# A change to a kernel

A Trainium2 kernel in raw Bass. Each change is traced through the code before it is run; then its result is given, and at the end why.

## The inputs

From the reference program:

~~~python
D_MODEL = 1024
BATCH = 1
SEQ = 256
DEPTH = 1
CHUNK = 64
N_META = 16
N_HEADS = 8
HEAD_DIM = 64
V_HEAD_DIM = 2 * HEAD_DIM
ATT_QK = N_HEADS * 2 * HEAD_DIM
ATT_V = N_HEADS * V_HEAD_DIM
CONV_CH = D_MODEL
CONV_K = 31
D_FF = 2816
FFN_CONV_K = 3
QB = 128
NEG_INF = -1e30
IN_COLS = 2 * ATT_QK + ATT_V + 2 * CONV_CH + 2 * D_MODEL
N_MEM = 256
EPS = 1e-6
NEG = -1e30
A_HEADS = 16
A_HEAD_DIM = 64
A_WIDTH = A_HEADS * A_HEAD_DIM
MOBA_BLOCK = 256
MOBA_TOPK = 3
MOBA_Q_CHUNK = 32
ROPE_THETA = 10000.0
B_HEADS = 8
B_KEY_DIM = 128
B_VAL_DIM = D_MODEL // B_HEADS
B_KEY_WIDTH = B_HEADS * B_KEY_DIM
B_VAL_WIDTH = B_HEADS * B_VAL_DIM
HGRN_CHUNK = 64
X_HEADS = 4
X_HEAD_DIM = D_MODEL // X_HEADS
FFN_HIDDEN = ((8 * D_MODEL + 3 * 256 - 1) // (3 * 256)) * 256
IN_WIDTHS = (A_WIDTH, A_WIDTH, A_WIDTH, B_KEY_WIDTH, B_KEY_WIDTH, B_VAL_WIDTH, B_VAL_WIDTH, D_MODEL, D_MODEL)
IN_WIDTH = A_WIDTH * 3 + B_KEY_WIDTH * 2 + B_VAL_WIDTH * 2 + D_MODEL * 2
def setup_inputs(seed=0):
    out = dict(first_inputs(seed))
    for name, value in second_inputs(seed + 1).items():
        if name != "x":
            out[name + "_2"] = value
    return out
def setup_inputs(seed=0):
    import zlib
    import numpy as np
    out = dict(_drawn_inputs(seed))
    spreads = {}
    factors = {'lambda_k1': 3.355,
     'lambda_q2': 3.542,
     'conv_dw_b': 3.691,
     'conv_ln_b': 6.857,
     'ffn_dw_b': 3.499,
     'norm_mix_g_2': 5.071,
     'hgrn_lb_logits_2': 3.103,
     'hgrn_norm_g_2': 8.0,
     'norm_x_g_2': 8.0,
     'norm_mem_g_2': 8.0,
     'norm_ffn_g_2': 16.42,
     'final_norm_g_2': 7.768}
    for name, (base, spread) in spreads.items():
        noise = np.random.default_rng([zlib.crc32(name.encode()), seed]).standard_normal(out[name].shape)
        drawn = base * np.exp(spread * noise) if base else spread * noise
        out[name] = __import__('jax').numpy.asarray(drawn.astype(out[name].dtype))
    for name, factor in factors.items():
        out[name] = (out[name] * factor).astype(out[name].dtype)
    return out
~~~

## The kernel

This version passes the check below. Parts that the changes do not touch are left out, as marked.

~~~python
from contextlib import ExitStack
import concourse.bass as bass
from concourse import mybir
F32 = mybir.dt.float32
F32R = mybir.dt.float32r
I32 = mybir.dt.int32
ALU = mybir.AluOpType
ACT = mybir.ActivationFunctionType
AX = mybir.AxisListType.X
P = 128
D = 1024
KB = D // P
SEQ = 256
# ... lines 14 to 17 left out
TQ = T1 - Q0
HEADS = 8
HD = 64
CHUNK = 64
TAPS = 31
# ... lines 23 to 45 left out
AT = {}
# ... lines 47 to 112 left out
    def bank(self, phase, t):
        return self.at[phase][7][t]
# ... lines 115 to 118 left out
STREAM = Stream()
CREDITED = ("tile_read", "bank_full", "bank_read", "probs_ready", "level_ready", "decay_ready", "conv_ready", "conv_added", "act_ready")
INPUTS = {"mix1": 0, "mem": 1, "mixed1": 2, "ffn1": 3, "mix2": 4, "oh": 5, "mixed2": 6, "cross": 7, "ffn2": 8}
# ... lines 122 to 138 left out
class Tally:
    def __init__(self, engine):
        self.engine, self.base, self.inside, self.i, self.body = engine, {}, {}, None, {}
    def before(self, sem, k=1):
        v = self.now(sem)
        (self.base if self.i is None else self.inside)[sem.name] = \
            (self.base if self.i is None else self.inside).get(sem.name, 0 if self.i is not None else credit(sem.name)) + k
        return v
    def next(self, sem, k=1):
        self.before(sem, k)
        return self.now(sem)
    def now(self, sem, but=0):
        v = self.base.get(sem.name, credit(sem.name)) - but
        if self.i is not None:
            v = self.i * self.body.get(sem.name, 0) + (v + self.inside.get(sem.name, 0))
        return v
# ... lines 155 to 164 left out
def hold(eng, sem, value):
    if not (isinstance(value, int) and value <= 0):
        eng.wait_ge(sem, value)
def blocks_kernel(nc, a):
    ctx = ExitStack()
    with ctx:
# ... lines 171 to 176 left out
        def sem(name):
            return ctx.enter_context(nc.semaphore(name))
# ... lines 179 to 182 left out
        xT = sb("xT", [P, KB, T1])
        sq = sb("sq", [P, KB, T1])
# ... lines 185 to 189 left out
        gates, att = branch[:, 0:2 * KB, :], branch[:, 2 * KB:3 * KB, :]
        act = sb("act", [P, FT, SEQ])
        work = sb("work", [P, 4864])
# ... lines 193 to 197 left out
        x_high = rounded("x_high", [P, KB, T1], "xT")
        x_low = rounded("x_low", [P, KB, TQ], "glu")
# ... lines 200 to 205 left out
        mixed_high = rounded("mixed_high", [P, KB, TQ], "act")
        ya_high = rounded("ya_high", [P, KB, SEQ], "branch", 2 * KB * TQ)
        ya_low = rounded("ya_low", [P, KB, SEQ], "conv")
        oh_high = rounded("oh_high", [P, KB, SEQ], "res")
        oh_low = rounded("oh_low", [P, KB, SEQ], "act", KB * SEQ)
# ... lines 211 to 214 left out
        ps = ctx.enter_context(nc.psum_tensor("ps", [P, 8, 512], F32))
        def carve(region, at, *shape):
            n = 1
            for d in shape:
                n *= d
            flat = region[:, at:at + n]
            if len(shape) == 1:
                return flat
            if len(shape) == 2:
                return flat.rearrange("p (a b) -> p a b", b=shape[1])
            return flat.rearrange("p (a b c) -> p a b c", b=shape[1], c=shape[2])
        def col(name, j=0, n=1):
            return table[:, AT[name] + j:AT[name] + j + n] if isinstance(j, int) else \
                table[:, bass.ds(j + AT[name], n)]
        ones, ident = col("ones", 0, P), col("ident", 0, P)
# ... lines 230 to 256 left out
        og = carve(actf, 0, KB, SEQ)
        oh = carve(actf, 2048, KB, SEQ)
# ... lines 259 to 261 left out
        k_r = carve(work, 512, 2, SEQ)
        rope_t = carve(work, 1024, 2, SEQ)
        vA = carve(work, 1536, 2, CW)
        iN = carve(work, 2048, 2, CW)
        p2 = carve(work, 2560, 3 * P)
        p2T = carve(work, 2944, 3 * P)
        tanh_q = carve(work, 3328, 2, SEQ)
        qh = carve(work, 3840, 2, SEQ)
# ... lines 270 to 275 left out
        ql = carve(sqf, 1024, len(LEVELS), P)
        kx = carve(sqf, 1920, P)
        amat = carve(actf, 4096, 3, P)
# ... lines 279 to 286 stand in the diff
        pX = carve(work, 0, 2, SEQ)
        pXT = carve(work, 512, 2, SEQ)
        nmax, rsum, rden, coef = (small[:, 2 * j:2 * j + 2] for j in range(4))
# ... lines 290 to 292 left out
        hgrn_g = small[:, 88:96]
# ... lines 294 to 300 left out
        tile_read = [sem(f"tile_read{b}") for b in range(4)]
        bank_full = {b: sem(f"bank_full{b}") for b in range(2, 9)}
        bank_read = {b: sem(f"bank_read{b}") for b in range(2, 8)}
        dve_step, act_step, pool_step = sem("dve_step"), sem("act_step"), sem("pool_step")
        consts_ready = sem("consts_ready")
        squared, rooted, normed = sem("squared"), sem("rooted"), sem("normed")
# ... lines 307 to 315 left out
        mixed = sem("mixed")
        tap0, gate_act = sem("tap0"), sem("gate_act")
        act_ready = [sem("act_ready0"), sem("act_ready1")]
        sigmoid_ready, forget_ready, log_ready, cum_ready, lb_exp = sem("sigmoid_ready"), sem("forget_ready"), sem("log_ready"), sem("cum_ready"), sem("lb_exp")
# ... lines 320 to 326 stand in the diff
        def spread(x, width):
            return x.rearrange("p (j o) -> p j o", o=1).to_broadcast([x.shape[0], x.shape[1], width])
        def splits_between(phase, then):
            return [(phase, 2, 2, 3), (phase, 3, 4, 5), (then, 0, 6, 7), (then, 1, 8, 8)]
        def low_half(eng, phase, i, c, half):
            slot, p = STREAM.at[phase][5][c % len(STREAM.at[phase][5])], STREAM.parity(phase, c)
            cols = slice(half * HALF_CHUNK, (half + 1) * HALF_CHUNK)
            eng.wait_ge(split_high, STREAM.split(phase, i, c) * 2 - half)
            eng.tensor_tensor(parts[:, LOW - HIGH + p, cols], ring[:, slot, cols], parts[:, p, cols].bitcast(F32), ALU.subtract)\
# ... lines 336 to 338 left out
        def _(sp):
# ... lines 340 to 344 left out
            def load(phase, i, c, free):
                first, _, _, _, _, slots, _, _ = STREAM.at[phase]
                for sem_, value in free:
                    sp.wait_ge(sem_, value)
                sp.dma_start(ring[:, slots[c], :], a["weights"][i * len(slots) + (first + c)]).then_inc(landed[slots[c]], 16)
# ... lines 350 to 372 left out
            for k in range(0, KB, 2):
                sp.wait_ge(normed, NORMS["out"] * KB + k + 2)
                sp.dma_start(a["out"][:, k:k + 2, :], xT[:, k:k + 2, 0:SEQ]).then_inc(out_sent, 16)
            sp.wait_ge(out_sent, 64)
# ... lines 377 to 386 stand in the diff
                    if ready is not None and t == 0:
                        pe.wait_ge(ready[0], ready[1] + k)
# ... lines 389 to 391 left out
            def by_token(phase, i, t, first, src, extra=None):
# ... lines 393 to 401 left out
                for k in range(KB):
                    mm = pe.matmul(ps[:, b, 0:CW], src(k, first, P), ring[:, slot, k * CW:(k + 1) * CW],
# ... lines 404 to 411 left out
            def norm_sum_of_two(width, which, src=sq, bank=4):
                hold(pe, rooted, n.before(rooted))
                hold(pe, bank_read[bank], n.now(bank_read[bank]))
                pe.wait_ge(summed, SUMS[which])
                pe.matmul(ps[:, bank, 0:width], ones, src[:, 0, 0:width], start=True, stop=False)
                pe.wait_ge(squared, n.next(squared, KB))
# ... lines 418 to 430 left out
            def token_sum_of_two(width, which):
                token_sums(((0, lambda: pe.wait_ge(summed, SUMS[which])),
                            (KB - 1, lambda: pe.wait_ge(squared, n.next(squared, KB)))), width)
# ... lines 434 to 479 left out
            def split_raw(phase, which, high_x, low_x, width):
                high, low = weight_parts(phase, 0)
                banks = [STREAM.bank(phase, e) for e in range(2)]
                def products(w, x, ks, ready=None, begin=False, end=False):
                    for k in ks:
                        if ready:
                            pe.wait_ge(ready, INPUTS[which] * KB + k + 1)
# ... lines 487 to 500 left out
                products(high, high_x, last, x_high_ready)
                products(low, high_x, last)
                products(high, low_x, last, x_low_ready, end=True)
            def split_late(phase, high_x, low_x, width, which, late):
                high, low = weight_parts(phase, 0)
                banks = [STREAM.bank(phase, e) for e in range(2)]
                def products(w, x, ks, begin=False, end=False):
                    for k in ks:
                        for e in range(2):
                            mm = pe.matmul(ps[:, banks[e], 0:width], w[:, k * CW + e * P:k * CW + e * P + P],
                                           x[:, k, 0:width], start=begin and k == 0, stop=end and k == KB - 1)
                            if end and k == KB - 1:
                                mm.then_inc(tile_done, 1)
                pe.wait_ge(split_high, STREAM.split(phase, 0, 0) * 2)
                for e in range(2):
# ... lines 516 to 521 stand in the diff
                products(high, low_x, range(KB - late))
                wait_low(phase, 0, 0)
# ... lines 524 to 530 stand in the diff
                    for k in range(KB):
                        if ready:
                            pe.wait_ge(ready, first + k + 1)
                        for e in es:
                            mm = pe.matmul(ps[:, banks[e], 0:width], w[:, k * CW + e * P:k * CW + e * P + P],
                                           x[:, k, first_token:first_token + width], start=begin and k == 0,
                                           stop=end and k == KB - 1)
                            if end and k == KB - 1:
                                mm.then_inc(tile_done, 1)
                if first is not None:
                    pe.wait_ge(split_high, STREAM.split(phase, i, c) * 2)
                    for e in range(2):
                        hold(pe, tile_read[banks[e]], STREAM.before(phase, i, 2 * c + e))
                    products((0, 1), high, x_high, begin=True, ready=x_high_ready)
                    wait_low(phase, i, c)
                    products((0, 1), low, x_high)
# ... lines 547 to 552 stand in the diff
            inverse_spread(5, T1)
            def scores1(u):
                h, i = u // 2, u % 2
# ... lines 556 to 577 left out
            def heads1(i, start=False):
                def proj(t):
# ... lines 580 to 585 left out
                    else:
                        pe.wait_ge(x_low_ready, 2 * KB)
# ... lines 588 to 644 left out
            def head_sums(src, width, ready, first=None):
                for b in range(4, 8):
                    hold(pe, bank_read[b], n.before(bank_read[b]))
                    pe.wait_ge(ready, n.next(ready) if first is None else first + b - 3)
                    pe.matmul(ps[:, b, 0:width], ones, src(b - 4), start=True, stop=True).then_inc(bank_full[b], 1)
# ... lines 650 to 670 left out
                tile("conv_out", 0, t, lambda k: conv[:, k, :], TQ, ready=(conv_act, 1))
            last_products = split_late("mix_out1", mixed_high, x_high, TQ, "mixed1", 1)
# ... lines 673 to 839 left out
                proj(15)
                n.leave(4)
            last_products = split_late("branch_a", ya_high, ya_low, SEQ, None, 2)
# ... lines 843 to 857 stand in the diff
            def scores_x(h):
                hold(pe, bank_read[4], n.before(bank_read[4]))
# ... lines 860 to 899 left out
            last_products = split_late("cross_out", ox_high, ox_low, SEQ, None, 2)
# ... lines 901 to 905 left out
            token_sums([(0, lambda: pe.wait_ge(summed, SUMS["last"])),
                        (6, lambda: pe.wait_ge(squared, n.next(squared, 7))),
                        (7, lambda: pe.wait_ge(squared, n.next(squared)))], SEQ)
            inverse_spread(4, SEQ)
        @block.scalar
        def _(sc):
            n = Tally("scalar")
            def act_fn(out, src, fn, sem_, **kw):
                ins = sc.activation(out, src, fn, **kw)
                ins.then_inc(sem_, 1)
                n.before(sem_)
                return ins
            def copy_tile(phase, i, t, out, src, scale=1.0, fn=ACT.Copy):
                b = STREAM.bank(phase, t)
                sc.wait_ge(tile_done, STREAM.done(phase, i, t))
                sc.activation(out, src, fn, scale=scale).then_inc(tile_read[b], 1)
            def root_of_mean(bank, width, count, eps, out, sem_):
                sc.wait_ge(bank_full[bank], n.next(bank_full[bank]))
                sc.activation(out, ps[:, bank, 0:width], ACT.Sqrt, bias=col(eps) if isinstance(eps, str) else eps,
                              scale=1.0 / count).then_inc(sem_, 1)
# ... lines 926 to 930 left out
            def high_parts(phase, i, c, free):
                slot, p = STREAM.at[phase][5][c % len(STREAM.at[phase][5])], STREAM.parity(phase, c)
                sc.wait_ge(landed[slot], STREAM.landed(phase, i, c))
                if free is not None:
                    sc.wait_ge(tile_done, free)
# ... lines 936 to 955 left out
            def exps1(u):
# ... lines 957 to 959 left out
                for m in range(2):
                    ins = sc.activation(ps[:, 4 + m, 0:width], ps[:, 4 + m, 0:width], ACT.Exp, bias=nmax[:, m:m + 1],
# ... lines 962 to 973 left out
            def heads1(i, start=False):
# ... lines 975 to 1007 left out
                sc.activation(vN[:, 1, :], ps[:, bk, 0:CW], ACT.Copy).then_inc(tile_read[bk], 1)
# ... lines 1009 to 1056 left out
            sc.activation(aMT[0:META, :, :], ps[0:META, 6, 0:LEAD * HEADS].rearrange("p (h q) -> p h q", q=LEAD),
                          ACT.Copy).then_inc(meta_T, 1)
            mem_v(4)
            sc.wait_ge(bank_full[7], n.next(bank_full[7]))
            sc.activation(att[:, :, 0:LEAD], ps[:, 7, 0:LEAD * HEADS].rearrange("p (h q) -> p h q", q=LEAD),
                          ACT.Copy).then_inc(bank_read[7], 1)
# ... lines 1063 to 1070 left out
            for j in range(4):
                root_of_mean(4 + j, TQ, P, "eps6", att_root[:, 0, j * TQ:(j + 1) * TQ], bank_read[4 + j])
            mem_v(5)
            root_of_mean(CONV_BANK, TQ, D, "eps5", root[:, 0:TQ], bank_read[CONV_BANK])
            for j in range(4):
                root_of_mean(4 + j, TQ, P, "eps6", att_root[:, 1, j * TQ:(j + 1) * TQ], bank_read[4 + j])
            mem_v(6)
            for k in range(KB):
# ... lines 1079 to 1081 left out
                sc.activation(conv[:, k, :], conv[:, k, :], ACT.Silu, scale=col("conv_ln_w", k),
                              bias=col("conv_ln_b", k)).then_inc(conv_act, 1)
            for t in range(KB):
                if t == 2:
                    high_parts("mix_out1", 0, 0, STREAM.done("mem_v", 0, 5))
# ... lines 1087 to 1093 stand in the diff
                    if d + 2 < 8:
                        high_parts(down, (d + 2) // 4, (d + 2) % 4, free[d])
                    else:
                        high_parts(down + "_end", 0, d + 2 - 8, free[d])
                    if between and d == 2:
                        between()
            def squares_of_sum(phase, src, then=None, raw=None, weight=None):
                load_table(ACT.Sqrt)
                for t in range(KB + 1):
# ... lines 1103 to 1105 left out
                    if t < KB:
                        b = STREAM.bank(phase, t)
                        sc.wait_ge(tile_read[b], STREAM.before(phase, 0, t) + 1)
                        act_fn(sq[:, t, 0:src(t).shape[-1]], src(t), ACT.Square, squared)
                        if raw is not None:
                            sc.activation(raw[:, t, 0:SEQ], src(t), ACT.Copy, scale=col(weight, t)).then_inc(x_high_ready, 1)
# ... lines 1112 to 1121 left out
            def ahead(phase, i, c, up):
                free = STREAM.done(phase, i, 2 * c + 1)
# ... lines 1124 to 1127 left out
            def ffn_taps(up, weights):
                def group(phase, i, j, g):
                    hold(sc, act_ready[g % 2], n.before(act_ready[g % 2], 2))
                    for e in range(4):
# ... lines 1132 to 1135 left out
                        act_fn(taps[:, 4 * (g % 2) + e, :], ps[:, bk, 0:SEQ], ACT.Identity, tap0,
                               scale=table[:, bass.ds(w * 3 + AT["ffn_dw_w"], 1)] if not isinstance(w, int) else col("ffn_dw_w", 3 * w),
                               bias=table[:, bass.ds(w + AT["ffn_dw_b"], 1)] if not isinstance(w, int) else col("ffn_dw_b", w))
# ... lines 1139 to 1207 left out
            def turned2():
                sc.wait_ge(bank_full[5], n.next(bank_full[5]))
                hold(sc, bank_full[8], n.now(bank_full[8]))
                sc.activation(p2T, ps[:, 5, 0:3 * P], ACT.Copy).then_inc(bank_read[5], 1)
                n.next(bank_full[8])
            def output2(i, s):
                sc.wait_ge(bank_full[8], n.now(bank_full[8]))
                sc.activation(ya_high[:, i * 2 + s, :], ps[:, VALUE_BANKS[s], 0:SEQ], ACT.Copy).then_inc(ya_rounded, 1)
            def hgrn_output(i, h):
                n.next(bank_full[3])
                sc.wait_ge(bank_full[3], n.next(bank_full[3]))
                sc.activation(oh[:, i * 2 + h, :], ps[:, 3, 0:SEQ], ACT.Copy).then_inc(bank_read[3], 1)
            sc.wait_ge(cum_ready, 2)
            with sc.Fori(0, 4) as i:
# ... lines 1222 to 1226 left out
                def tanh2(t, out, sem_):
                    sc.wait_ge(tile_done, STREAM.done("heads2", i, t))
                    sc.activation(out, ps[:, STREAM.bank("heads2", t), 0:SEQ], ACT.Tanh, scale=0.5).then_inc(sem_, 1)
# ... lines 1230 to 1273 left out
                copy2(12, gates[:, i * 2 + KB, 0:SEQ], fn=ACT.Tanh, scale=0.5)
# ... lines 1275 to 1277 left out
                copy2(13, gates[:, i * 2 + KB + 1, 0:SEQ], fn=ACT.Tanh, scale=0.5)
# ... lines 1279 to 1285 left out
                n.leave(4)
            load_table(ACT.Sqrt)
            sc.wait_ge(bank_read[3], 1 + 1 + 2 * HEADS)
# ... lines 1289 to 1304 stand in the diff
            high_parts("branch_b", 0, 1, STREAM.done("branch_a", 0, 7))
            for t in range(KB + 1):
                if t in (0, 2):
                    high_parts("branch_b", 0, t // 2 + 2, STREAM.done("branch_b", 0, t + 1))
                if t in (5, 8):
# ... lines 1310 to 1316 stand in the diff
                sc.wait_ge(max_ready, n.next(max_ready))
                for blk in range(2):
                    ins = sc.activation(pX[:, blk, :], ps[:, 4, blk * SEQ:(blk + 1) * SEQ], ACT.Exp,
                                        bias=nmax[:, blk:blk + 1], accum_out=rsum[:, blk:blk + 1])
                ins.then_inc(bank_read[4], 1)
            def turned_x(h):
                sc.wait_ge(bank_full[5], n.next(bank_full[5]))
                hold(sc, bank_full[6], n.now(bank_full[6]))
                sc.activation(pXT.rearrange("p a b -> p (a b)"), ps[:, 5, :], ACT.Copy).then_inc(bank_read[5], 1)
            def output_x(h):
                sc.wait_ge(bank_full[6], n.next(bank_full[6]))
                sc.activation(ox_high[:, 2 * h:2 * h + 2, :], ps[:, 6, :].rearrange("p (e t) -> p e t", t=SEQ), ACT.Copy)\
                  .then_inc(ox_rounded, 1)
# ... lines 1330 to 1368 left out
        def _(ve):
            n = Tally("vector")
            def step(ins):
                ins.then_inc(dve_step, 1)
                ve.wait_ge(dve_step, n.next(dve_step))
            def token_inverses(roots, columns):
                ve.wait_ge(token_rooted, roots)
                ve.reciprocal(token_root[:, 0:columns], token_root[:, 0:columns]).then_inc(token_inverse, 1)
# ... lines 1377 to 1384 left out
            def add_squares(which, src, width):
                for k in range(1, KB - 1):
                    ve.wait_ge(squared, SQUARES[which] * KB + k + 1)
                    ins = ve.tensor_tensor(src[:, 0, 0:width], src[:, 0, 0:width], src[:, k, 0:width], ALU.add)
                    if k < KB - 2:
                        step(ins)
                    else:
                        ins.then_inc(summed, 1)
# ... lines 1393 to 1442 left out
            def pair(j):
                return slice(j, j + 2) if isinstance(j, int) else bass.ds(j, 2)
            def conv_lead(j):
                w = col("conv_dw_w", j * TAPS, 2 * TAPS).rearrange("p (t k) -> p t k", k=TAPS)
                for l in range(LEAD):
                    ins = ve.tensor_tensor(lead_t[:, l, :, :], glu[:, pair(j), Q0 + l:Q0 + l + TAPS], w, ALU.mult)
                step(ins)
                step(ve.reduce_sum(lead_s, lead_t.rearrange("p l t k -> p t l k"), AX))
                bias = col("conv_dw_b", j, 2)
                step(ve.tensor_tensor(conv[:, pair(j), 0:LEAD], lead_s, spread(bias, LEAD), ALU.add))
            def conv_taps(j, first, end):
                for k in range(first, end):
                    for h in range(2):
# ... lines 1456 to 1463 left out
                        elif k < TAPS - 1:
                            ve.wait_ge(dve_step, n.now(dve_step, 1))
                            ve.scalar_tensor_tensor(acc, u, w, acc, ALU.mult, ALU.add).then_inc(dve_step, 1)
                            n.before(dve_step)
                        else:
                            ve.wait_ge(dve_step, n.now(dve_step, 1 - h))
# ... lines 1470 to 1519 left out
            ve.scalar_tensor_tensor(aM[0:LEAD, :, :], sM[0:LEAD, HEADS:, :], neg_lam[0:LEAD, :], sM[0:LEAD, 0:HEADS, :],
                                    ALU.mult, ALU.add).then_inc(meta_probs, 1)
# ... lines 1522 to 1524 left out
            for k in range(KB):
                ve.scalar_tensor_tensor(conv[:, k, :], ps[:, CONV_BANK, 0:TQ], -1.0 / D, conv[:, k, :], ALU.mult, ALU.add)\
                  .then_inc(centered, 1)
            add_squares("conv", xT, TQ)
            def gate_heads(g):
                heads = att[:, 4 * g:4 * g + 4, :].rearrange("p h t -> p (h t)")
                r_g = att_root[:, g, :]
                step(ve.reciprocal(r_g, r_g))
                step(ve.scalar_tensor_tensor(heads, heads, sub_w, r_g, ALU.mult, ALU.mult))
                ve.scalar_tensor_tensor(heads, gates[:, 4 * g:4 * g + 4, :].rearrange("p h t -> p (h t)"), 1.0, heads,
                                        ALU.add, ALU.mult).then_inc(att_gated, 1)
            n.next(bank_full[CONV_BANK])
            ve.wait_ge(bank_read[CONV_BANK], n.next(bank_read[CONV_BANK]))
            step(ve.reciprocal(rinv[:, 0:TQ], root[:, 0:TQ]))
# ... lines 1539 to 1547 stand in the diff
                if t == 2:
                    ve.wait_ge(bank_read[7], 1 + 4 * 4 + 1 + 2)
                    gate_heads(1)
# ... lines 1551 to 1560 stand in the diff
            def add_tiles(phase, dst, width, then=None, raw=None, low=None, weight=None, which=None):
                def low_raw(t):
                    ve.wait_ge(x_high_ready, INPUTS[which] * KB + t + 1)
                    ve.scalar_tensor_tensor(low[:, t, 0:SEQ], dst(t), col(weight, t), raw[:, t, 0:SEQ].bitcast(F32),
                                            ALU.mult, ALU.subtract).then_inc(x_low_ready, 1)
                for t in range(KB + 1):
                    if raw is not None and t == KB:
# ... lines 1568 to 1593 left out
            def tables1():
# ... lines 1595 to 1610 left out
                ve.tensor_tensor(lb_t[:, 8:16], l1, lb_t[:, 16:24], ALU.subtract).then_inc(consts_ready, 1)
# ... lines 1612 to 1623 left out
                step(ve.tensor_tensor(both_eps, col("eps6"), col("eps6"), ALU.mult))
                step(ve.tensor_scalar(both_col[:, :, 0], both_col[:, :, 0], col("eps6"), None, ALU.add))
# ... lines 1626 to 1686 left out
            def cumulate(i):
                for h in range(2):
                    for half in range(2):
                        part = bT[:, i * 2 + h, half * P:half * P + P]
                        ins = ve.tensor_tensor_scan(part, ones, part, 0.0, ALU.mult, ALU.add)
# ... lines 1692 to 1710 left out
            def place(l, bank, at, sem_):
                m = LEVELS[l]
                ve.sem_inc(place_waited, 1)
                ins = ve.copy_predicated(halves(diag, m)[:, :, 1, :], masks[:, l, :].rearrange("p (b m) -> p b m", m=m),
# ... lines 1715 to 1756 left out
            def silu2(i, t, x, tanh, out):
                b = STREAM.bank("heads2", t)
                ve.wait_ge(tanh_ready, n.next(tanh_ready))
                ve.scalar_tensor_tensor(out, tanh, 1.0, ps[:, b, 0:SEQ], ALU.add, ALU.mult).then_inc(tile_read[b], 1)
            def low_values(i, s):
                ve.wait_ge(ya_rounded, i * 2 + (s + 1))
                ve.tensor_tensor(ya_low[:, i * 2 + s, :], ps[:, VALUE_BANKS[s], 0:SEQ],
                                 ya_high[:, i * 2 + s, :].bitcast(F32), ALU.subtract).then_inc(bank_read[VALUE_BANKS[s]], 1)
# ... lines 1765 to 1770 left out
            def heads2(i, scan):
# ... lines 1772 to 1818 left out
                silu2(i, 14, 0, tanh_o[:, 0, :], og[:, i * 2, :])
                low_values(i, 1)
                silu2(i, 15, 0, tanh_o[:, 1, :], og[:, i * 2 + 1, :])
# ... lines 1822 to 1827 left out
            def gate_a(ts):
                for t in ts:
                    b = STREAM.bank("branch_a", t)
# ... lines 1831 to 1866 stand in the diff
                    ve.wait_ge(split_low[1], STREAM.split("branch_b", 0, 3))
                    low_v("mix_out2", 0, 0)
            low_mixed(7)
# ... lines 1870 to 1877 stand in the diff
                    ve.wait_ge(tile_done, STREAM.done("cross_q", 0, t))
                    ve.scalar_tensor_tensor(qX[:, t, :], ps[:, b, 0:SEQ], SEQ ** -0.5, rinv[:, 0:SEQ], ALU.mult, ALU.mult)\
                      .then_inc(tile_read[b], 1)
            def low_output(h):
                ve.wait_ge(ox_rounded, h + 1)
                ve.tensor_tensor(ox_low[:, 2 * h:2 * h + 2, :], ps[:, 6, :].rearrange("p (e t) -> p e t", t=SEQ),
                                 ox_high[:, 2 * h:2 * h + 2, :].bitcast(F32), ALU.subtract).then_inc(bank_read[6], 1)
# ... lines 1885 to 1932 left out
        def _(gp):
# ... lines 1934 to 1936 left out
            def add_squares(which, first, end, width, last=KB - 2):
                for k in range(first, end):
                    gp.wait_ge(squared, SQUARES[which] * KB + k + 1)
                    if k > 1:
                        gp.wait_ge(added, n.now(added))
                    ins = gp.tensor_tensor(sq[:, 0, 0:width], sq[:, 0, 0:width], sq[:, k, 0:width], ALU.add)
                    if k < last:
                        ins.then_inc(added, 1)
                        n.before(added)
                    else:
                        ins.then_inc(summed, 1)
            def hidden_parts(j):
                for x in range(2):
                    gp.tensor_copy(act_high[:, j + x, :], branch[:, j + x, 0:SEQ]).then_inc(hidden_high, 1)
                for x in range(2):
                    gp.wait_ge(hidden_high, n.next(hidden_high))
                    gp.sem_inc(diff_waited, 1)
# ... lines 1954 to 1988 left out
            def made1(phase, i, g):
                gp.wait_ge(act_ready[g], n.next(act_ready[g], 2))
            def made2(phase, i, g):
                for t in (4 * g + 2, 4 * g + 3):
                    gp.wait_ge(tile_read[STREAM.bank(phase, t)], STREAM.before(phase, i, t) + 1)
# ... lines 1994 to 1996 left out
            def add_conv(j):
                for x in range(2):
                    gp.wait_ge(conv_added, n.now(conv_added))
                    gp.tensor_tensor(rinv[:, 0:TQ], rinv[:, 0:TQ], conv[:, j + x, :], ALU.add).then_inc(conv_added, 1)
                    n.before(conv_added)
            gp.memset(rinv[:, 0:TQ], 0.0).then_inc(pool_step, 1)
            gp.wait_ge(pool_step, n.next(pool_step))
            for c in range(8):
                if c == 1:
                    gp.wait_ge(x_low_ready, KB)
                both("heads1", 0, c)
            with gp.Fori(0, 3) as i:
                n.enter("heads1", i)
                for c in range(8):
                    both("heads1", i + 1, c)
                    if c == 4:
                        gp.wait_ge(conv_ready, i * 2 + (1 + 2))
# ... lines 2014 to 2020 left out
            gp.wait_ge(final_ready, 1)
            for k in range(KB):
                gp.wait_ge(final_scaled, k + 1)
                gp.tensor_tensor(res2[:, k, :], res2[:, k, :], final_root, ALU.mult).then_inc(final_done, 1)
# ... lines 2025 to 2028 left out
            gp.wait_ge(cum_ready, 2)
            gp.memset(kl, 0.0).then_inc(pool_step, 1)
            gp.wait_ge(pool_step, n.next(pool_step))
            with gp.Fori(0, 4) as i:
                n.enter("heads2", i)
                gp.wait_ge(cum_ready, i * 2 + 2)
                for x in (0, 1, "low 2", 2, 3, "low 3", 4, 5, 6, "low 4", 7, 8, "low 5", 9, 10, "low 6", 11, 12, 13,
# ... lines 2036 to 2043 left out
                    hold(gp, decay_ready, n.now(decay_ready) - (x != 0))
                    n.before(decay_ready, 1 + (x % 7 == 6))
                    gp.sem_inc(diff_waited, 1)
                    gp.tensor_tensor(d[:, :, 0, :], middle, b[:, :, 0, :], ALU.subtract)
                    gp.tensor_tensor(d[:, :, 1, :], b[:, :, 1, :], middle, ALU.subtract).then_inc(diff_ready, 1)
                n.leave(4)
# ... lines 2050 to 2058 stand in the diff
            low_g("mix_out2", 0, 1)
            add_squares("cross", 1, 2, SEQ)
            low_g("mix_out2", 0, 2)
# ... lines 2062 to 2145 left out
~~~

## The check

Each version is built for the chip and then run in the instruction-level simulator with its race detector on. The run must end, and the outputs must be finite and agree with the reference within bounds. A version can fail by a data race, a semaphore race, a deadlock, NaN or inf, wrong values, a read of memory that it has not written, or a refusal by the build. The simulator fills memory that was never written with NaN and refuses most reads of bytes that still belong to an earlier tile.

## Change 1, to the kernel above

~~~diff
--- before.py
+++ after.py
@@ -279,8 +279,6 @@
         cos = carve(work, 4352, SEQ)
         sin = carve(work, 4608, SEQ)
         tanh_o = carve(actf, 4992, 2, SEQ)
-        branch_t = carve(work, 0, 2, SEQ)
-        head_root = carve(work, 512, 2, 4 * SEQ)
         rope_a, rope_b, rope_c = (carve(work, 3072 + SEQ * j, SEQ) for j in range(3))
         pos_i = rope_c.bitcast(I32)
         qX = carve(conv_f, 0, KB, SEQ)
@@ -320,7 +318,7 @@
         angle_ready, rope_ready = sem("angle_ready"), sem("rope_ready")
         diff_ready, decay_ready, level_ready, khs_ready = (sem(n) for n in ("diff_ready", "decay_ready", "level_ready", "khs_ready"))
         hgrn_ready, tanh_ready, roped = sem("hgrn_ready"), sem("tanh_ready"), sem("roped")
-        hgrn_scaled, hgrn_gated, ya_rounded, ox_rounded = sem("hgrn_scaled"), sem("hgrn_gated"), sem("ya_rounded"), sem("ox_rounded")
+        head_summed, head_rooted, ya_rounded, ox_rounded = sem("head_summed"), sem("head_rooted"), sem("ya_rounded"), sem("ox_rounded")
         split_high, split_low = sem("split_high"), [sem("split_low0"), sem("split_low1")]
         x_high_ready, x_low_ready, hidden_high, hidden_low = (sem(n) for n in ("x_high_ready", "x_low_ready", "hidden_high", "hidden_low"))
         place_waited, diff_waited = sem("place_waited"), sem("diff_waited")
@@ -377,10 +375,14 @@
         @block.tensor
         def _(pe):
             n = Tally("tensor")
+            def mixed_read(which, t):
+                if t >= 4:
+                    pe.wait_ge(x_low_ready, INPUTS[which] * KB + t - 3)
             def tile(phase, i, t, moving, width, ready=None):
                 b, c, e = STREAM.bank(phase, t), t // 2, t % 2
                 slot = STREAM.at[phase][5][c]
                 hold(pe, tile_read[b], STREAM.before(phase, i, t))
+                mixed_read("mixed1", t)
                 if e == 0:
                     pe.wait_ge(landed[slot], STREAM.landed(phase, i, c))
                 for k in range(KB):
@@ -516,6 +518,8 @@
                     hold(pe, tile_read[banks[e]], STREAM.before(phase, 0, e))
                 if which is not None:
                     pe.wait_ge(x_high_ready, INPUTS[which] * KB + KB - late)
+                if which == "mixed1":
+                    pe.wait_ge(x_low_ready, INPUTS[which] * KB + 6)
                 products(high, high_x, range(KB - late), begin=True)
                 if which is not None:
                     pe.wait_ge(x_low_ready, INPUTS[which] * KB + KB - late)
@@ -524,7 +528,7 @@
                 products(low, high_x, range(KB - late))
                 return lambda: (products(high, high_x, range(KB - late, KB)), products(low, high_x, range(KB - late, KB)),
                                 products(high, low_x, range(KB - late, KB), end=True))
-            def split_chunk(phase, i, c, width, first=None, x_low=x_low, x_high=x_high, first_token=0):
+            def split_chunk(phase, i, c, width, first=None, x_low=x_low, x_high=x_high, first_token=0, free=None):
                 high, low = weight_parts(phase, c)
                 banks = [STREAM.bank(phase, 2 * c + e) for e in range(2)]
                 def products(es, w, x, begin=False, end=False, ready=None):
@@ -547,6 +551,8 @@
                     products((0, 1), high, x_low, end=True, ready=x_low_ready)
                     return
                 for e in range(2):
+                    if free is not None:
+                        mixed_read(free, 2 * c + e)
                     split_tile(phase, i, 2 * c + e, x_high, x_low, width)
             pe.wait_ge(table_in, 16)
             token_sum_of_two(T1, "mix1")
@@ -843,15 +849,22 @@
             for b in VALUE_BANKS:
                 hold(pe, bank_read[b], n.now(bank_read[b]))
             last_products()
-            head_sums(lambda j: sq[:, j, 0:SEQ], SEQ, squared)
+            for h in range(HEADS):
+                b = 4 + h // 2
+                if h % 2 == 0:
+                    hold(pe, bank_read[b], n.now(bank_read[b]))
+                pe.wait_ge(squared, n.next(squared))
+                pe.matmul(ps[:, b, h % 2 * SEQ:(h % 2 + 1) * SEQ], ones, sq[:, h, 0:SEQ], start=True, stop=True)\
+                  .then_inc(head_summed, 1)
             hold(pe, bank_read[3], n.now(bank_read[3]))
             for c in range(1, 4):
                 split_chunk("branch_a", 0, c, SEQ, x_high=ya_high, x_low=ya_low)
-                if c == 1:
-                    head_sums(lambda j: sq[:, 4 + j, 0:SEQ], SEQ, squared)
-            split_chunk("branch_b", 0, 0, SEQ, first=INPUTS["oh"] * KB, x_high=oh_high, x_low=oh_low)
+            last_products = split_late("branch_b", oh_high, oh_low, SEQ, "oh", 2)
+            pe.wait_ge(x_low_ready, INPUTS["oh"] * KB + KB)
+            last_products()
             for c in range(1, 4):
-                split_chunk("branch_b", 0, c, SEQ, x_high=oh_high, x_low=oh_low)
+                split_chunk("branch_b", 0, c, SEQ, x_high=oh_high, x_low=oh_low, free="mixed2")
+            pe.wait_ge(x_low_ready, INPUTS["mixed2"] * KB + 6)
             split_chunk("mix_out2", 0, 0, SEQ, first=INPUTS["mixed2"] * KB)
             for c in range(1, 4):
                 split_chunk("mix_out2", 0, c, SEQ)
@@ -1087,7 +1100,7 @@
                 if t == 4:
                     high_parts("mix_out1", 0, 1, STREAM.done("mem_v", 0, 7))
                 sc.wait_ge(mixed, t + 1)
-                sc.activation(mixed_high[:, t, :], xT[:, t, 0:TQ], ACT.Copy).then_inc(x_high_ready, 1)
+                sc.activation(mixed_high[:, t, :], ps[:, STREAM.bank("conv_out", t), 0:TQ], ACT.Copy).then_inc(x_high_ready, 1)
             def down_high(down, between=None):
                 free = [STREAM.done(down, d // 4, d % 4) for d in range(8)] + [STREAM.done(down + "_end", 0, 0)]
                 for d in range(9):
@@ -1289,16 +1302,18 @@
             for h in range(HEADS):
                 act_fn(sq[:, h, 0:SEQ], oh[:, h, :], ACT.Square, squared)
             def head_roots(g):
-                for j in range(4):
-                    root_of_mean(4 + j, SEQ, P, "eps6", head_root[:, g, j * SEQ:(j + 1) * SEQ], bank_read[4 + j])
+                for b in range(4 + 2 * g, 6 + 2 * g):
+                    sc.wait_ge(head_summed, 2 * (b - 3))
+                    sc.activation(ps[:, b, :], ps[:, b, :], ACT.Sqrt, bias=col("eps6"), scale=1.0 / P).then_inc(head_rooted, 1)
             def round_heads(g):
                 for h in range(4 * g, 4 * g + 4):
-                    sc.wait_ge((hgrn_gated, hgrn_ready)[g], h % 4 + 1)
-                    sc.activation(oh_high[:, h, :], oh[:, h, :], ACT.Copy).then_inc(x_high_ready, 1)
+                    sc.wait_ge(hgrn_ready, h + 1)
+                    sc.activation(oh_high[:, h, :], ps[:, 4 + h // 2, h % 2 * SEQ:(h % 2 + 1) * SEQ], ACT.Copy)\
+                      .then_inc(x_high_ready, 1)
             head_roots(0)
+            head_roots(1)
             high_parts("branch_a", 0, 2, STREAM.done("branch_a", 0, 1))
             high_parts("branch_a", 0, 3, STREAM.done("branch_a", 0, 3))
-            head_roots(1)
             round_heads(0)
             high_parts("branch_b", 0, 0, STREAM.done("branch_a", 0, 5))
             round_heads(1)
@@ -1310,7 +1325,8 @@
                     high_parts("mix_out2", 0, t // 8, STREAM.done("branch_b", 0, 5 + t // 8 * 2))
                 if t < KB:
                     sc.wait_ge(mixed, KB + t + 1)
-                    sc.activation(x_high[:, t, 0:SEQ], sq[:, t, 0:SEQ], ACT.Copy).then_inc(x_high_ready, 1)
+                    sc.activation(x_high[:, t, 0:SEQ], ps[:, STREAM.bank("branch_b", t), 0:SEQ], ACT.Copy)\
+                      .then_inc(x_high_ready, 1)
             squares_of_sum("mix_out2", lambda t: res2[:, t, :], "cross_q", cross_high, "norm_x_g_2")
             root_of_mean(4, SEQ, D, "eps6", root[:, 0:SEQ], rooted)
             def exps_x(h):
@@ -1539,9 +1555,9 @@
             for k in range(KB):
                 ve.tensor_tensor(conv[:, k, :], conv[:, k, :], rinv[:, 0:TQ], ALU.mult).then_inc(conv_scaled, 1)
             def low_mixed1(t):
+                z = ps[:, STREAM.bank("conv_out", t), 0:TQ]
                 ve.wait_ge(x_high_ready, INPUTS["mixed1"] * KB + t + 1)
-                ve.tensor_tensor(x_high[:, t, 0:TQ], xT[:, t, 0:TQ], mixed_high[:, t, :].bitcast(F32), ALU.subtract)\
-                  .then_inc(x_low_ready, 1)
+                ve.tensor_tensor(x_high[:, t, 0:TQ], z, mixed_high[:, t, :].bitcast(F32), ALU.subtract).then_inc(x_low_ready, 1)
             ve.wait_ge(bank_read[7], 1 + 4 * 4 + 1 + 1)
             gate_heads(0)
             for t in range(KB):
@@ -1551,10 +1567,10 @@
                 ve.wait_ge(att_gated, t // 4 + 1)
                 b = STREAM.bank("conv_out", t)
                 ve.wait_ge(tile_done, STREAM.done("conv_out", 0, t))
-                ve.scalar_tensor_tensor(xT[:, t, 0:TQ], gates[:, KB + t, :], 1.0, ps[:, b, 0:TQ], ALU.add, ALU.mult)\
-                  .then_inc(tile_read[b], 1)
+                z = ps[:, b, 0:TQ]
+                ve.scalar_tensor_tensor(z, gates[:, KB + t, :], 1.0, z, ALU.add, ALU.mult).then_inc(tile_read[b], 1)
                 ve.wait_ge(tile_read[b], STREAM.before("conv_out", 0, t) + 1)
-                ve.tensor_tensor(xT[:, t, 0:TQ], xT[:, t, 0:TQ], att[:, t, :], ALU.add).then_inc(mixed, 1)
+                ve.tensor_tensor(z, z, att[:, t, :], ALU.add).then_inc(mixed, 1)
                 if t >= 1:
                     low_mixed1(t - 1)
             low_mixed1(KB - 1)
@@ -1831,36 +1847,43 @@
                     ve.wait_ge(tile_done, STREAM.done("branch_a", 0, t))
                     ve.scalar_tensor_tensor(xT[:, t, 0:SEQ], gates[:, t, 0:SEQ], 1.0, ps[:, b, 0:SEQ], ALU.add, ALU.mult)\
                       .then_inc(tile_read[b], 1)
+            def head_at(h):
+                return ps[:, 4 + h // 2, h % 2 * SEQ:(h % 2 + 1) * SEQ]
+            def gate_b(pair):
+                ve.wait_ge(head_rooted, pair + 1)
+                step(ve.reciprocal(ps[:, 4 + pair, :], ps[:, 4 + pair, :]))
+                for h in (2 * pair, 2 * pair + 1):
+                    ins = ve.scalar_tensor_tensor(head_at(h), oh[:, h, :], hgrn_g[:, h:h + 1], head_at(h), ALU.mult, ALU.mult)
+                    if h % 2:
+                        step(ins)
+                for h in (2 * pair, 2 * pair + 1):
+                    ve.tensor_tensor(head_at(h), head_at(h), og[:, h, :], ALU.mult).then_inc(hgrn_ready, 1)
+            def low_b(heads):
+                for h in heads:
+                    ve.wait_ge(x_high_ready, INPUTS["oh"] * KB + h + 1)
+                    ve.tensor_tensor(oh_low[:, h, :], head_at(h), oh_high[:, h, :].bitcast(F32), ALU.subtract)\
+                      .then_inc(x_low_ready, 1)
             gate_a(range(2))
-            for g in range(2):
-                ve.wait_ge(bank_read[7], n.next(bank_read[7]))
-                step(ve.reciprocal(head_root[:, g, :], head_root[:, g, :]))
-                gate_a(range(2 + 2 * g, 4 + 2 * g))
-                for j in range(4):
-                    h = 4 * g + j
-                    ins = ve.scalar_tensor_tensor(oh[:, h, :], oh[:, h, :], hgrn_g[:, h:h + 1],
-                                                  head_root[:, g, j * SEQ:(j + 1) * SEQ], ALU.mult, ALU.mult)
-                    if g == 0:
-                        ins.then_inc(hgrn_scaled, 1)
-                    else:
-                        step(ins)
-                        ve.tensor_tensor(oh[:, h, :], oh[:, h, :], og[:, h, :], ALU.mult).then_inc(hgrn_ready, 1)
-            for h in range(HEADS):
-                ve.wait_ge(x_high_ready, INPUTS["oh"] * KB + h + 1)
-                ve.tensor_tensor(oh_low[:, h, :], oh[:, h, :], oh_high[:, h, :].bitcast(F32), ALU.subtract)\
-                  .then_inc(x_low_ready, 1)
+            gate_b(0)
+            gate_b(1)
+            gate_a(range(2, 4))
+            gate_b(2)
+            low_b(range(4))
+            gate_a(range(4, 6))
+            gate_b(3)
+            low_b(range(4, 8))
             gate_a(range(6, 8))
             def low_mixed(t):
                 ve.wait_ge(x_high_ready, INPUTS["mixed2"] * KB + t + 1)
-                ve.tensor_tensor(x_low[:, t, 0:SEQ], sq[:, t, 0:SEQ], x_high[:, t, 0:SEQ].bitcast(F32), ALU.subtract)\
-                  .then_inc(x_low_ready, 1)
+                z = ps[:, STREAM.bank("branch_b", t), 0:SEQ]
+                ve.tensor_tensor(x_low[:, t, 0:SEQ], z, x_high[:, t, 0:SEQ].bitcast(F32), ALU.subtract).then_inc(x_low_ready, 1)
             for t in range(KB):
                 b = STREAM.bank("branch_b", t)
                 ve.wait_ge(tile_done, STREAM.done("branch_b", 0, t))
-                ve.scalar_tensor_tensor(branch_t[:, t % 2, :], gates[:, KB + t, 0:SEQ], 1.0, ps[:, b, 0:SEQ], ALU.add, ALU.mult)\
-                  .then_inc(tile_read[b], 1)
+                z = ps[:, b, 0:SEQ]
+                ve.scalar_tensor_tensor(z, gates[:, KB + t, 0:SEQ], 1.0, z, ALU.add, ALU.mult).then_inc(tile_read[b], 1)
                 ve.wait_ge(tile_read[b], STREAM.before("branch_b", 0, t) + 1)
-                ve.tensor_tensor(sq[:, t, 0:SEQ], xT[:, t, 0:SEQ], branch_t[:, t % 2, :], ALU.add).then_inc(mixed, 1)
+                ve.tensor_tensor(z, z, xT[:, t, 0:SEQ], ALU.add).then_inc(mixed, 1)
                 if t >= 1:
                     low_mixed(t - 1)
                 if t == 7:
@@ -1870,8 +1893,7 @@
             low_v("mix_out2", 0, 1)
             add_tiles("mix_out2", lambda t: res2[:, t, :], SEQ, "cross_q", cross_high, cross_low, "norm_x_g_2", "cross")
             inverse_root(SEQ, 2)
-            n.next(bank_full[4], 3)
-            n.next(bank_read[4], 2)
+            n.next(bank_full[4])
             def query_x(h):
                 for t in (2 * h, 2 * h + 1):
                     b = STREAM.bank("cross_q", t)
@@ -2050,9 +2072,6 @@
             gp.wait_ge(split_low[1], STREAM.split("heads2", 3, 9))
             both("branch_a", 0, 2)
             both("branch_a", 0, 3)
-            for h in range(4):
-                gp.wait_ge(hgrn_scaled, h + 1)
-                gp.tensor_tensor(oh[:, h, :], oh[:, h, :], og[:, h, :], ALU.mult).then_inc(hgrn_gated, 1)
             for c in range(4):
                 both("branch_b", 0, c)
             low_g("mix_out2", 0, 0)
~~~

### Trace

1. The diff, in order.
 - `branch_t` and `head_root` (views of `work`) go.
 - `hgrn_scaled, hgrn_gated` become `head_summed, head_rooted`.
 - PE `tile` gains `mixed_read`, a wait on `x_low_ready`.
 - `split_late` gains an `x_low_ready` wait of +6 for "mixed1".
 - `split_chunk` gains `free`.
 - Eight head sums go two per bank into banks 4-7; branch_b chunk 0 uses `split_late`.
 - Scalar: `mixed_high`, `x_high` and `oh_high` are copied from PSUM; head roots are taken in place.
 - Vector: mixed values and gated heads stay in PSUM; `gate_b` and `low_b` are new; two tally skips change.
 - Pool: the `hgrn_gated` loop goes.

2. Mixed1 reuse of tile banks. `tile_read` has four semaphores, so tiles live in banks 0-3. Could PE overwrite z before its low part is read? Assuming rotation by four, tile 4 replaces tile 0 and waits `x_low_ready` ≥ 16+1; tile 7 waits 20, after `low_mixed1(3)`. Then mix_out1 tiles 0 and 1 replace conv_out tiles 4 and 5 and wait 16+6, after `low_mixed1(5)`. Its `last_products` call is in a left-out line. The waits printed match the reuse distance.

3. Can that wait deadlock? Tile 4 needs low 0, run by Vector in trip t=1, which needs tile 1 and Scalar's copy of t=0. Tile 7 needs low 3, run in trip 4, which needs tile 4. No cycle. `tile` is printed being called only for conv_out; any other call is left out.

4. Mixed1 aliases. `x_high` lies over `xT`. Formerly xT held the sum; now only `x_high[:, t, 0:TQ]` is written there, and PE reads that as `low_x`. The earlier conv squares in xT were consumed before `bank_read[CONV_BANK]`, which Vector waited on. Clean.

5. Operand rules. `scalar_tensor_tensor(z, gates, 1.0, z)`, `tensor_tensor(z, z, att)`, `tensor_tensor(z, z, xT)` and the `head_at` forms in `gate_b` each have one tensor input in PSUM and write fp32. The Trainium skill's PSUM page allows one PSUM tensor input to VectorE and 4-byte writes. Legal. No GpSimd instruction gets a PSUM operand.

6. Head sums. Even h writes columns 0:256 and odd h 256:512 of bank 4+h//2, both `start=True, stop=True`. The second start clears the written bits, not data, and nothing accumulates afterwards. Scalar waits `head_summed` ≥ 2*(b-3): 2, 4, 6, 8 for banks 4-7, so both halves exist before the 512-column root. Vector's `gate_b(pair)` waits `head_rooted` ≥ pair+1 on bank 4+pair. Matching.

7. Tally counts. The removed `head_sums` calls and roots each used `bank_full` and `bank_read` of banks 4-7 twice, and all are gone: PE uses `n.now`, Scalar drops both, and Vector's `n.next(bank_full[4], 3)` becomes one while its bank_read skip of 2 goes. `squared` still advances eight times. Next use of bank 4 by PE follows `x_low_ready` ≥ 48, which is after every `low_b`. The counts agree.

8. Branch_b. `split_late` with "oh" waits `x_high_ready` 46 and `x_low_ready` 46, then 48 before the last two k. Eight incs come from `round_heads` and eight from `low_b`. `x_high_ready` 48 is not waited on by PE directly, but `low_b(7)` waited for it. Ordered.

9. Queue order in the oh section. Scalar: roots, branch_a parts 2 and 3 (after tiles 1 and 3), round 0-3, branch_b part 0 (tile 5), round 4-7. Vector: gate_a 0-1, gate_b 0 and 1, gate_a 2-3, gate_b 2, low 0-3, gate_a 4-5, gate_b 3, low 4-7, gate_a 6-7. Tile 5 needs banks 0 and 1 freed by gate_a 0-1; branch_b tile 0 needs gate_a 4-5. No cycle.

10. `oh_low` lies over `oh` (act offset 2048 both). `low_b(h)` overwrites oh[h] after `gate_b` consumed it, and the Square reads come earlier through `squared`, `head_summed`, `head_rooted`. In `gate_b` the even head's product has no increment, but the odd head's step follows it on VectorE's strict FIFO queue. Bytes are ordered.

11. Mixed2. Tile 4 waits 49, tile 7 waits 52; mix_out2 waits 54 for banks 0 and 1. Scalar t=2 waits for tile 3, which needs no mixed read. The x_high write over `xT[t]` follows `mixed`, whose add read `xT[t]`. `low_mixed(7)` is awaited by the first mix_out2 chunk before tiles 2 and 3. Each bank passes Vector, Scalar, Vector, PE in turn.

12. Does the same turn-taking hold for banks 4-7, where two heads share a bank? `gate_b` ends with `ve.tensor_tensor(head_at(h), head_at(h), og[:, h, :], ALU.mult).then_inc(hgrn_ready, 1)` for each head. For pair 3, head 6 raises `hgrn_ready` to 7; Scalar's `sc.wait_ge(hgrn_ready, h + 1)` for h=6 passes and reads bank 7 columns 0:256. Vector next reads and writes bank 7 columns 256:512 for head 7. No wait orders those two accesses. Scalar may already be standing at that wait, since it needs branch_a tile 5 done and heads 4-5 before it.

13. The converse occurs in `low_b`. After Scalar copies head 0, `x_high_ready` is 41 and Vector may read bank 4 columns 0:256 for `low_b(0)`. Scalar goes straight on to head 1, since `hgrn_ready` ≥ 2 was met long before, and reads bank 4 columns 256:512. Again nothing orders the pair. For heads 0-3 Vector may instead arrive late, after all four copies; for heads 6 and 7 Vector follows closely.

14. The bytes are disjoint, so is that harmless? The Trainium skill's PSUM page says ScalarE and VectorE on one bank and quadrant at once raise a collision, disjoint columns and read against read included, and that guarding must be by bank. All 128 partitions are used, so quadrants coincide. The old code rooted one bank whole into SBUF and rounded from SBUF, so this meeting is new. A detector that goes only by bytes would let it pass; the printed lines do not decide that.

15. Pool. The removed loop took only its own waits on `hgrn_scaled`; `both("branch_b", 0, c)` carries its own. `oh` is no longer touched by Pool. Clean.

16. Weighing. Deadlock, counts, aliases and operand legality close. The one open fault is steps 12 and 13: Scalar and Vector in one of banks 4-7 with per-head rather than per-bank handoffs. It depends on timing for heads 0-3 and is likely for heads 6-7. The forecast is a PSUM bank conflict, first met in the oh rounding, with real doubt about whether disjoint halves are reported.

Verdict before the run: it fails with a data race (chance of passing: 47 in 100).

### Result

The version failed with a data race.

~~~text
PsumBankConflict: PSUM bank conflict (core 0): Activation READ(ps) and the earlier DVE WRITE(ps) both use PSUM bank 4, partitions 0-31, and nothing orders them: the earlier instruction is DVE instruction #1131 and engine Activation is only synchronized with DVE instructions through #1130.
Prior Instruction I-11363 : DVE TensorTensor out=[dt.float32@ps_set+2304:[[4096, 128], [1, 256]]] in=[dt.float32@ps_set+2304:[[4096, 128], [1, 256]], dt.float32@act_set+256:[[5632, 128], [1, 256]]] op=AluOpType.mult  update:S[hgrn_ready]++1
Current Instruction I-8279 : ACT Activation wait:S[hgrn_ready]>=1 out=[dt.float32r@oh_high_61_set:[[2048, 128], [1, 256]]] in=[dt.float32@ps_set+2048:[[4096, 128], [1, 256]], 0, 1, 0] func=ActivationFunctionType.Copy  update:S[x_high_ready]++1
  F
~~~

## Trying a fix

Step 12 found this, here already at heads 0 and 1: Activation waits `hgrn_ready`>=1 to read ps+2048, while DVE #1131 writes ps+2304, both bank 4. The repair must hand banks over by head pair; the converse in step 13 needs the same in `low_b`.

~~~diff
--- before.py
+++ after.py
@@ -1308,5 +1308,5 @@
             def round_heads(g):
                 for h in range(4 * g, 4 * g + 4):
-                    sc.wait_ge(hgrn_ready, h + 1)
+                    sc.wait_ge(hgrn_ready, h // 2 * 2 + 2)
                     sc.activation(oh_high[:, h, :], ps[:, 4 + h // 2, h % 2 * SEQ:(h % 2 + 1) * SEQ], ACT.Copy)\
                       .then_inc(x_high_ready, 1)
@@ -1861,5 +1861,5 @@
             def low_b(heads):
                 for h in heads:
-                    ve.wait_ge(x_high_ready, INPUTS["oh"] * KB + h + 1)
+                    ve.wait_ge(x_high_ready, INPUTS["oh"] * KB + h // 2 * 2 + 2)
                     ve.tensor_tensor(oh_low[:, h, :], head_at(h), oh_high[:, h, :].bitcast(F32), ALU.subtract)\
                       .then_inc(x_low_ready, 1)
~~~

Scalar now reads a head bank only after both gated products there, and Vector returns only after both copies. Waits reach 2, 4, 6, 8 and 42 to 48, all supplied. `gate_b` signals both heads before any `low_b` of that pair, so no cycle appears. The remaining risk is a later fault, likely in left-out counts or in the mixed2 banks, that this stop concealed. Chance of passing: 80 in 100.

The patched version passed the check.

The run confirms that no bank conflict remains under the check; the patched version was not run on a chip. It cures the fault and keeps the gated heads in PSUM. It gives up the copy of an even head beside its partner's product, and the low part of an even head beside its partner's copy. The two hunks ran together, so the one in `low_b` is not proven alone. "Scalar now reads a head bank only after both gated products there" fits `round_heads` alone: `head_roots` reads those banks earlier.

## Why change 1 failed

The deciding rule stands in the message and on the Trainium skill's PSUM page: two engines must be ordered by bank and quadrant, not by address. Before the change `round_heads` and the low parts read `oh` in SBUF, where a handoff per head is enough, and each of banks 4-7 held the sums of one head at a time.

By that page a chip would suffer wherever the accesses coincide: `PSUM_COLLISION`, status 1004 and mostly wrong data for the reader, disjoint columns included.

The trace in hindsight. Step 12 decided it, although its example is pair 3 and the run stopped at pair 0.

Step 14 is false in "The old code rooted one bank whole into SBUF": `root_of_mean(4 + j, SEQ, ...)` read 256 of a bank's 512 columns, one head per bank. Its open doubt is settled: the checker goes by bank, and reports disjoint halves.

Step 16's ranking, "likely for heads 6-7", was a timing guess; missing order alone sufficed.

Step 13's second meeting is not in the message; the patched version orders it too. Step 2 assumed the rotation by four.

To carry over. When a change packs two values into one PSUM bank and two engines hand them over, check that every access of one engine is ordered, before or after, against every access of the other to the same bank and quadrant, not just against those to the half being passed.
